# A change to a kernel

A Trainium2 kernel in raw Bass. Each change is traced through the code before it is run; then its result is given, and at the end why.

## The inputs

From the reference program:

~~~python
D_MODEL = 1024
BATCH = 1
SEQ = 512
DEPTH = 2
GRID_W = 64
CTX_LEN = 256
ROPE_THETA = 10000.0
RMS_EPS = 1e-6
GLA_HEADS = 4
GLA_DK = 64
GLA_DV = 128
GLA_RANK = 16
GLA_TAU = 16.0
GLA_CHUNK = 64
SWA_HEADS = 8
SWA_KV_HEADS = 2
SWA_HD = 64
WINDOW = 128
SWA_BLOCK = WINDOW
MLA_HEADS = 8
MLA_Q_RANK = 512
MLA_KV_RANK = 256
MLA_NOPE = 128
MLA_ROPE = 64
MLA_V = 128
MLA_BLOCK = 128
MLA_SCALE = (MLA_NOPE + MLA_ROPE) ** -0.5
N_EXPERTS = 64
TOP_K = 8
N_GROUPS = 8
TOPK_GROUPS = 4
D_EXPERT = 256
D_SHARED = 256
ROUTED_SCALE = 2.5
MOE_BLOCK = 128
EVEN_SPLITS = (GLA_HEADS * GLA_DK, GLA_HEADS * GLA_DK, GLA_HEADS * GLA_DV, GLA_HEADS * GLA_DV, GLA_RANK, GLA_RANK, SWA_HEADS * SWA_HD, SWA_KV_HEADS * SWA_HD, SWA_KV_HEADS * SWA_HD)
EVEN_IN = sum(EVEN_SPLITS)
EVEN_OUT = GLA_HEADS * GLA_DV + SWA_HEADS * SWA_HD
ODD_SPLITS = (MLA_Q_RANK, MLA_KV_RANK, MLA_ROPE)
ODD_IN = sum(ODD_SPLITS)
ODD_OUT = MLA_HEADS * MLA_V
N_EVEN = (DEPTH + 1) // 2
N_ODD = DEPTH // 2
~~~

The reference program's inputs, by name, type and shape:

~~~text
x: float32 [1, 512, 1024]
c: float32 [1, 1024]
ctx: float32 [1, 256, 1024]
c_ctx: float32 [1024]
w_mod: float32 [2, 1024, 6144]
b_mod: float32 [2, 6144]
g_mix_pre: float32 [2, 1024]
g_mix_post: float32 [2, 1024]
g_ffn_pre: float32 [2, 1024]
g_ffn_post: float32 [2, 1024]
w_in_e: float32 [1, 1024, 2336]
gla_wa2: float32 [1, 2, 16, 256]
gla_ba: float32 [1, 2, 256]
gla_norm: float32 [1, 128]
swa_sink: float32 [1, 8]
w_out_e: float32 [1, 1024, 1024]
w_in_o: float32 [1, 1024, 832]
mla_q_norm: float32 [1, 512]
mla_kv_norm: float32 [1, 256]
w_uq: float32 [1, 512, 1536]
w_ukv: float32 [1, 256, 2048]
w_out_o: float32 [1, 1024, 1024]
w_router: float32 [2, 1024, 64]
b_router: float32 [2, 64]
w_exp_gate: float32 [2, 64, 1024, 256]
w_exp_up: float32 [2, 64, 1024, 256]
w_exp_down: float32 [2, 64, 256, 1024]
w_sh_gate: float32 [2, 1024, 256]
w_sh_up: float32 [2, 1024, 256]
w_sh_down: float32 [2, 256, 1024]
~~~

## The kernel

This version passes the check below. Parts that the changes do not touch are left out, as marked.

~~~python
from contextlib import ExitStack
import numpy as np
import concourse.bass as bass
from concourse import mybir
F32 = mybir.dt.float32
I32 = mybir.dt.int32
ALU = mybir.AluOpType
ACT = mybir.ActivationFunctionType
AX = mybir.AxisListType.X
P = 128
D = 1024
KD = D // P
NCTX, NLAT = 256, 512
T = NCTX + NLAT
NT = T // P
CT = NCTX // P
DEPTH = 2
EPS = 1e-6
GH, GDK, GDV, GRANK, GTAU = 4, 64, 128, 16, 16.0
SH, SKV, SHD, WIN = 8, 2, 64, 128
MH, MQR, MKR, MN, MR, MV = 8, 512, 256, 128, 64, 128
# ... lines 22 to 47 left out
class Phase:
# ... lines 49 to 58 left out
    def sb(self, name, shape, dt=F32):
        return self.stack.enter_context(self.nc.sbuf_tensor(self.tag + name, shape, dt))
    def ps(self, name, shape, dt=F32):
        return self.stack.enter_context(self.nc.psum_tensor(self.tag + name, shape, dt))
    def sem(self, name):
        s = self.nc.alloc_semaphore(self.tag + name)
        self.sems.append(s)
        return s
# ... lines 67 to 88 left out
def start(tr):
    nc, dr = tr.nc, tr.dram
    N = 2 * D // 512
    with Phase(nc) as ph:
# ... lines 93 to 103 left out
        with ph.block() as block:
            @block.sync
            def _(sp):
# ... lines 107 to 114 left out
                sp.dma_start(tr.ident[:], dr["c_ident"]).then_inc(h_loaded, 16)
# ... lines 116 to 166 left out
        self.tr, self.nc = tr, tr.nc
# ... lines 168 to 260 left out
def load_group(eng, tr, w, w_loaded, g):
    w_dram = tr.dram["w_in_e"][0].rearrange("(p k) n -> p k n", k=KD)
    a, b = EVEN_GROUPS[g]
    if g == 2:
        for i in range(2 * SKV):
            src = SK0 + (i // 2) * SHD
            eng.dma_start(w[0][:, :, i * SHD:(i + 1) * SHD], w_dram[:, :, src:src + SHD]).then_inc(w_loaded[0], 16)
# ... lines 268 to 270 left out
def even_project(tr, uT, qkT, aT, sqT, skT, v, gs, sv, spare, w, w_loaded):
    nc, dr = tr.nc, tr.dram
    HALF = T // 2
# ... lines 274 to 285 left out
    MC, MBUF, ABUF = 256, 5, 4
# ... lines 287 to 297 left out
    with Phase(nc) as ph:
# ... lines 299 to 303 left out
        part = [ph.sb(f"part{i}", [P, MC]) for i in range(ABUF)]
# ... lines 305 to 310 left out
        def target(kind, i, x):
            cols = slice(x * HALF, (x + 1) * HALF)
# ... lines 313 to 323 left out
        with ph.block() as block:
# ... lines 325 to 340 left out
            def _(pe):
                for n, (g, kind, i, x) in enumerate(jobs):
# ... lines 343 to 373 left out
                    if n == slots + 1:
                        pe.wait_ge(copied, 1)
                        nc.tensor.transpose(mturn[:], columns, tr.ident[:]).then_inc(mod_turned, 1)
# ... lines 377 to 406 left out
            def _(act):
                for n, (g, kind, i, x) in enumerate(jobs):
# ... lines 409 to 412 left out
                    if engines[n] == "act":
                        dst, m, cnt = target(kind, i, x)
                        act.wait_ge(product, n + 1)
                        nc.scalar.activation(dst, bank[n % NB][0:m, 0:cnt], ACT.Silu if kind == "g" else ACT.Copy) \
# ... lines 417 to 423 stand in the diff
        wa = ph.sb("wa", [2 * GRANK, 2, GH * GDK])
        ba = ph.sb("ba", [P, 4])
        reset = ph.sb("reset", [P, T])
        mid, total = ph.sb("mid", [P, 4, NT]), ph.sb("total", [P, 4, NT])
        low = [ph.ps(f"low{i}", [P, 512]) for i in range(8)]
        loaded, cleared, logits = ph.sem("wa2_loaded"), ph.sem("cleared"), ph.sem("logits")
        split, absed, exped, logged = ph.sem("z_split"), ph.sem("absed"), ph.sem("exped"), ph.sem("logged")
        decay, summed, mids = ph.sem("decay_done"), ph.sem("summed"), ph.sem("mids_done")
        relative, carried = ph.sem("relative_done"), ph.sem("carry_summed")
        factor_q, factor_k, carry_done = ph.sem("factor_q"), ph.sem("factor_k"), ph.sem("carry_done")
        products = ph.sem("products_done")
        with ph.block() as block:
            @block.sync
            def _(sp):
                sp.wait_ge(cleared, 1)
                for d in range(2):
                    sp.dma_start(wa[d * GRANK:(d + 1) * GRANK, d, :], dr["gla_wa2"][0, d]).then_inc(loaded, 16)
                    sp.dma_start(ba[:, 2 * d:2 * d + 2], dr["gla_ba"][0, d].rearrange("(j p) -> p j", p=P),
# ... lines 442 to 444 left out
            def _(pe):
                pe.wait_ge(loaded, 64)
                for x in range(4):
                    for hf in range(2):
                        mm = nc.tensor.matmul(low[2 * x + hf][:, 0:HALF], wa[:, x // 2, (x % 2) * P:(x % 2 + 1) * P],
                                              aT[:, hf * HALF:(hf + 1) * HALF], start=True, stop=True)
                    mm.then_inc(logits, 1)
            @block.vector
            def _(dve):
# ... lines 454 to 458 left out
                for x in range(4):
                    dve.wait_ge(absed, 2 * x + 2)
                    for hf in range(2):
                        cols = slice(hf * HALF, (hf + 1) * HALF)
# ... lines 463 to 467 left out
                for x in range(4):
                    dve.wait_ge(logged, x + 1)
                    nc.vector.tensor_tensor(kb[:, x, :], kb[:, x, :], qa[:, x, :], ALU.subtract).then_inc(decay, 1)
# ... lines 471 to 488 left out
                for d in range(2):
                    for a, b in zip(ORDER[d], ORDER[d][1:]):
                        xs = slice(2 * d, 2 * d + 2)
                        nc.vector.tensor_tensor(carry[:, d, b, :], mid[:, xs, b], mid[:, xs, a], ALU.subtract) \
# ... lines 493 to 496 left out
                        nc.vector.tensor_tensor(carry[:, d, b, :], carry[:, d, b, :], total[:, xs, tot], ALU.add) \
                            .then_inc(carried, 1)
                        n += 1
                for x in range(4):
                    dve.wait_ge(factor_q, x + 1)
                    nc.vector.scalar_tensor_tensor(qa[:, x, :], qkT[:, x % 2, :], float(GDK ** -0.5), qa[:, x, :],
# ... lines 503 to 508 stand in the diff
                        .then_inc(products, 1)
            @block.scalar
            def _(act):
                act.wait_ge(loaded, 64)
                for x in range(4):
                    act.wait_ge(logits, x + 1)
                    for hf in range(2):
                        nc.scalar.activation(qa[:, x, hf * HALF:(hf + 1) * HALF], low[2 * x + hf][:, 0:HALF],
                                             ACT.Abs, bias=ba[:, x:x + 1]).then_inc(absed, 1)
                for x in range(4):
                    act.wait_ge(absed, 2 * x + 2)
                    nc.scalar.activation(qa[:, x, :], qa[:, x, :], ACT.Exp, scale=-1.0).then_inc(exped, 1)
                for x in range(4):
                    act.wait_ge(exped, x + 1)
                    nc.scalar.activation(qa[:, x, :], qa[:, x, :], ACT.Ln, bias=tr.ones[:, 0:1]).then_inc(logged, 1)
                for x in range(4):
                    act.wait_ge(relative, x + 2)
                    nc.scalar.activation(qa[:, x, :], kb[:, x, :], ACT.Exp, scale=1.0 / GTAU).then_inc(factor_q, 1)
                    act.wait_ge(factor_q, x + 1)
                    nc.scalar.activation(kb[:, x, :], kb[:, x, :], ACT.Exp, scale=-1.0 / GTAU).then_inc(factor_k, 1)
                act.wait_ge(carried, 4 * (NT - 1))
                for d in range(2):
                    b = ORDER[d][0]
                    for lo, hi in ((0, b), (b + 1, NT)):
# ... lines 533 to 542 stand in the diff
        turned, placed, gained = ph.sem("keys_turned"), ph.sem("keys_placed"), ph.sem("gained")
        added, state = ph.sem("gain_added"), ph.sem("state_done")
        with ph.block() as block:
            @block.sync
            def _(sp):
                load_ahead(sp)
            @block.tensor
            def _(pe):
                def turn_keys(c):
                    if c >= 2:
                        pe.wait_ge(placed, c - 1)
                    for x in range(4):
                        mm = nc.tensor.transpose(turn[c % 2][:, x, :], kb[:, x, c * P:(c + 1) * P], tr.ident[:])
                    mm.then_inc(turned, 1)
                turn_keys(0)
                for c in range(NT):
# ... lines 559 to 561 left out
                    for x in range(4):
                        for i in range(2):
                            head = 2 * (x % 2) + i
                            mm = nc.tensor.matmul(gain[c][i * GDK:(i + 1) * GDK, x, :],
                                                  kbt[:, c, x, i * GDK:(i + 1) * GDK],
                                                  v[:, c, head * GDV:(head + 1) * GDV], start=True, stop=True)
                    mm.then_inc(gained, 1)
            @block.scalar
            def _(act):
# ... lines 571 to 576 stand in the diff
                for s in range(NT - 1):
                    for d in range(2):
                        a, b = ORDER[d][s], ORDER[d][s + 1]
# ... lines 580 to 602 stand in the diff
        modulation = ModulationEnd(tr, ph)
        with ph.block() as block:
            @block.sync
            def _(sp):
                sp.dma_start(mask[:], dr["c_causal"]).then_inc(loaded, 16)
                sp.dma_start(norm[:], dr["gla_norm"].to_broadcast([P, GDV])).then_inc(loaded, 16)
                modulation.sync(sp)
            @block.tensor
            def _(pe):
# ... lines 612 to 661 stand in the diff
                    dve.wait_ge(squared, c + 1)
                    nc.vector.reduce_sum(ss[:, c, :], sq[:], AX).then_inc(reduced, 1)
                    if c == 2:
                        modulation.vector(dve)
# ... lines 666 to 668 left out
                for c in range(NT):
                    o = cat[:, c, 0:GH * GDV].rearrange("p (h e) -> p h e", h=GH)
                    nc.vector.tensor_tensor(o, o, rs[:, c, :].unsqueeze(2).to_broadcast([P, GH, GDV]), ALU.mult) \
                        .then_inc(normed, 1)
                for c in range(NT):
                    o = cat[:, c, 0:GH * GDV]
                    dve.wait_ge(normed, c + 1)
                    dve.wait_ge(gated, c + 1)
                    nc.vector.tensor_tensor(o, o, gs[:, c, :], ALU.mult)
            @block.scalar
# ... lines 679 to 687 stand in the diff
            def _(pool):
                pool.wait_ge(loaded, 32)
                for c in range(NT):
                    g = gs[:, c, :].rearrange("p (h e) -> p h e", h=GH)
                    nc.gpsimd.tensor_tensor(g, g, norm[:].unsqueeze(1).to_broadcast([P, GH, GDV]), ALU.mult) \
                        .then_inc(gated, 1)
def rotate(tr, parts):
    nc, dr = tr.nc, tr.dram
    N = len(parts)
    with Phase(nc) as ph:
        rope = ph.sb("rope", [P, 2, NLAT])
        swap = ph.sb("swap", [P, P])
        part = ph.sb("part", [P, 2, NLAT])
# ... lines 701 to 703 left out
        with ph.block() as block:
# ... lines 705 to 722 left out
            def _(dve):
                dve.wait_ge(loaded, 32)
                for n, x in enumerate(parts):
# ... lines 726 to 732 left out
                    nc.vector.tensor_tensor(x, x, part[:, n % 2, :], ALU.add).then_inc(rotated, 1)
def window_attention(tr, sqT, skT, sv, cat):
    nc, dr = tr.nc, tr.dram
    NK = NCTX + 3 * P
# ... lines 737 to 742 left out
    with Phase(nc) as ph:
        s = [ph.sb(f"s{i}", [P, SH, NK]) for i in range(2)]
        pT = ph.sb("pT", [P, CT + 3, SH, P])
        mask = ph.sb("mask", [P, 2, NK])
        sink = ph.sb("sink", [P, SH])
        top, m, nm = ph.sb("top", [P, NT, SH]), ph.sb("m", [P, NT, SH]), ph.sb("nm", [P, NT, SH])
        es, total, den = ph.sb("es", [P, NT, SH]), ph.sb("total", [P, NT, SH]), ph.sb("den", [P, NT, SH])
# ... lines 750 to 763 stand in the diff
            n = before(t + 1) - before(t)
            for i in range(max(SH, n + LAG)):
                yield (i if i < SH and t + 1 < NT else None), (before(t) + i - LAG if LAG <= i < n + LAG else None)
        with ph.block() as block:
            @block.sync
            def _(sp):
                sp.dma_start(mask[:], dr["c_band"]).then_inc(loaded, 16)
                sp.dma_start(sink[:], dr["swa_sink"].to_broadcast([P, SH])).then_inc(loaded, 16)
            @block.tensor
            def _(pe):
                def score(t, head):
                    near = keys(t)[0][CT:]
                    n = t * SH + head
                    if n >= 2:
                        pe.wait_ge(masked, n - 1)
# ... lines 779 to 785 left out
                    mm.then_inc(scored, 1)
                def turn_quad(n):
                    t, b, q = quads[n]
                    pe.wait_ge(probs, SH * t + 4 * (q + 1))
                    if n >= 2:
                        pe.wait_ge((placed_v, placed_a)[n % 2], n // 2)
                    for i in range(4):
                        mm = nc.tensor.transpose(turn[n % 2][:, i, :], s[t % 2][:, 4 * q + i, b * P:(b + 1) * P],
                                                 tr.ident[:])
                    mm.then_inc(turned, 1)
                def values(t):
# ... lines 797 to 820 stand in the diff
                def mask_scores(t, head):
                    nk = len(keys(t)[0]) * P
                    n = t * SH + head
                    dve.wait_ge(scored, n + 1)
                    if t >= 2:
                        dve.wait_ge(turned, before(t - 1))
                    nc.vector.tensor_tensor_reduce(s[t % 2][:, head, 0:nk], raw[n % 2][:, NCTX:NCTX + nk],
                                                   mask[:, keys(t)[1], 0:nk], 1.0, NEG, ALU.add, ALU.max,
                                                   top[:, t, head:head + 1]).then_inc(masked, 1)
                def maxima(t):
                    dve.wait_ge(masked, SH * (t + 1))
# ... lines 832 to 836 left out
                def place(n):
                    t, b, q = quads[n]
                    if t >= 1:
                        dve.wait_ge(attended, t)
                    dve.wait_ge(turned, n + 1)
                    nc.vector.tensor_copy(pT[:, b, 4 * q:4 * q + 4, :], turn[0][:]).then_inc(placed_v, 1)
                def norm(t):
                    dve.wait_ge(sinks, t + 1)
                    dve.wait_ge(probs, SH * (t + 1))
                    nc.vector.tensor_tensor(den[:, t, :], total[:, t, :], es[:, t, :], ALU.add).then_inc(summed, 1)
# ... lines 847 to 868 stand in the diff
                    nk = len(keys(t)[0]) * P
                    act.wait_ge(negated, t + 1)
                    for head in range(SH):
                        nc.scalar.activation(s[t % 2][:, head, 0:nk], s[t % 2][:, head, 0:nk], ACT.Exp,
                                             bias=nm[:, t, head:head + 1], scale=scale,
                                             accum_out=total[:, t, head:head + 1]).then_inc(probs, 1)
                    act.wait_ge(diff, t + 1)
                    nc.scalar.activation(es[:, t, :], ed[:, t, :], ACT.Exp).then_inc(sinks, 1)
                def place(t):
                    for n in range(before(t), before(t + 1)):
                        if n % 2 == 1:
                            _, b, q = quads[n]
                            if t >= 1:
# ... lines 882 to 892 stand in the diff
        def sb(name, shape):
            return st.enter_context(nc.sbuf_tensor(name, shape, F32))
        cat = sb("cat_e", [P, NT, D])
        with ExitStack() as st:
            early, aT = sb("early", [P, 3, NT * GH * GDV]), sb("aT", [2 * GRANK, T])
            qkT = early[:, 0, :].rearrange("p (x t) -> p x t", x=4)
            v, gs = (early[:, i, :].rearrange("p (t n) -> p t n", t=NT) for i in (1, 2))
            with ExitStack() as st:
                sqT, skT = sb("sqT", [P, SH // 2, T]), sb("skT", [P, SKV, T])
                sv = sb("sv", [P, NT, SKV * SHD])
                with ExitStack() as st:
                    uT, w = sb("uT_e", [P, KD, T]), [sb(f"w_in_e{i}", [P, KD, SK0 - A0]) for i in range(2)]
                    w_loaded = [nc.alloc_semaphore(f"w_in_e_loaded{i}") for i in range(2)]
                    def load_ahead(sp):
                        for g in range(2):
                            load_group(sp, tr, w, w_loaded, g)
                    norm_transpose(tr, layer, uT, load_ahead)
                    even_project(tr, uT, qkT, aT, sqT, skT, v, gs, sv, cat, w, w_loaded)
                rotate(tr, [sqT[:, i, NCTX:T] for i in range(SH // 2)] + [skT[:, i, NCTX:T] for i in range(SKV)])
                window_attention(tr, sqT, skT, sv, cat)
            with ExitStack() as late:
                w_out = late.enter_context(nc.sbuf_tensor("w_out_e", [P, KD, D], F32))
# ... lines 915 to 925 stand in the diff
    return tr.mod_row[layer, i, s:s + 1, :].to_broadcast([P, D])
def mix_out(tr, layer, cat, vT, tiles, w, w_loaded):
    nc = tr.nc
    n_t = len(tiles)
    kinds = [0, 1] if tiles[0] < CT else [0]
    with Phase(nc) as ph:
# ... lines 932 to 947 left out
        with ph.block() as block:
# ... lines 949 to 994 left out
            def _(act):
                def place_cat(n):
# ... lines 997 to 999 left out
                    nc.scalar.copy(cT[n % 2][:, 4:8, :], cb[1][:]).then_inc(cat_a, 1)
# ... lines 1001 to 1007 left out
                def place_v(n):
                    act.wait_ge(v_turned, 2 * n + 2)
                    nc.scalar.copy(vT[:, tiles[n], 4:8, :], vb[1][:]).then_inc(v_a, 1)
# ... lines 1011 to 1072 left out
def route(tr, layer, vT, picks, tiles, ring, xg, gu_landed, down_landed):
    nc, dr = tr.nc, tr.dram
    n_t = len(tiles)
    with Phase(nc) as ph:
        wr = ph.sb("wr", [P, KD, NE])
        bias = ph.sb("bias", [P, NE])
        before, name = ph.sb("before", [P, P]), ph.sb("name", [P, NT, TOPK])
        iota, repeat = ph.sb("iota", [P, P]), ph.sb("repeat", [P, QUADS, P])
        quad, row_of = ph.sb("quad", [P, 1]), ph.sb("row_of", [P, 1])
# ... lines 1082 to 1096 left out
        both, rounds, shares, ends, starts, share_ends, one32 = \
            (ph.sb(x, C) for x in ("both", "rounds", "shares", "ends", "starts", "share_ends", "one32"))
# ... lines 1099 to 1113 left out
        HALF = n_t // 2
# ... lines 1115 to 1124 left out
        by_expert, lT_read, logits, scored = (ph.sem(x) for x in ("by_expert", "logits_read", "logits", "scored"))
# ... lines 1126 to 1130 left out
        with ph.block() as block:
            @block.sync
            def _(sp):
                sp.dma_start(wr[:], dr["w_router"][layer].rearrange("(p k) e -> p k e", k=KD)).then_inc(loaded, 16)
                sp.dma_start(bias[:], dr["b_router"][layer:layer + 1].to_broadcast([P, NE])).then_inc(loaded, 16)
# ... lines 1136 to 1138 left out
                sp.dma_start(quad[:], dr["c_quad"]).then_inc(tabled, 16)
# ... lines 1140 to 1188 left out
            def _(act):
                act.wait_ge(logits, 1)
                nc.scalar.activation(score[:].rearrange("p (s n) e -> p s (n e)", s=2), lg[:, :, 0:HALF * NE],
                                     ACT.Sigmoid).then_inc(scored, 1)
# ... lines 1193 to 1197 left out
            def _(dve):
# ... lines 1199 to 1211 left out
                dve.wait_ge(scored, 1)
# ... lines 1213 to 1380 left out
def experts(tr, layer, cat, ring, xg, picks, tiles, gu_landed, down_landed):
# ... lines 1382 to 1390 left out
    with Phase(nc) as ph:
# ... lines 1392 to 1410 left out
        seen, all_stored = ph.sem("index_seen"), ph.sem("all_stored")
# ... lines 1412 to 1422 left out
        added, squared, rooted = ph.sem("added"), ph.sem("squared"), ph.sem("rooted")
# ... lines 1424 to 1444 left out
        with ph.block() as block:
            @block.sync
            def _(sp):
                y = tr.rows_y.rearrange("(t p k) n -> t p k n", p=P, k=TOPK)
                sp.wait_ge(all_stored, 2)
                for j, (n, k) in enumerate(seq):
                    if j >= BUFS:
                        sp.wait_ge(added, j - BUFS + 1)
# ... lines 1453 to 1527 left out
            def _(pe):
# ... lines 1529 to 1565 left out
                def down_split(q, g, slot, n, small):
# ... lines 1567 to 1569 left out
                    for half in range(2):
                        cols = slice(half * 512, (half + 1) * 512)
# ... lines 1572 to 1623 left out
                def down(n):
                    pe.wait_ge(s_h_placed, n + 1)
                    if n == 1:
                        steps = last_block(pe) + 1
                        pe.wait_ge(y_v, steps)
                        pe.wait_ge(y_a, steps)
# ... lines 1630 to 1644 left out
            def _(act):
# ... lines 1646 to 1648 left out
                def read_y(q, g, n16):
# ... lines 1650 to 1652 left out
                    nc.scalar.copy(ys[q][:, 512:D], yb[1]).then_inc(y_a, 1)
# ... lines 1654 to 1694 left out
                def read_gate_up(n):
# ... lines 1696 to 1699 left out
                    nc.scalar.copy(s_up[n % 2][:], gu[n % 2][:, DE:2 * DE]).then_inc(s_gu_read, 1)
                def place_hidden(n):
# ... lines 1702 to 1704 left out
                    nc.scalar.copy(s_hT[n % 2][:], hb[:]).then_inc(s_h_placed, 1)
# ... lines 1706 to 1744 left out
            def _(dve):
# ... lines 1746 to 1810 left out
                for j, (n, k) in enumerate(seq):
                    ft = f[n % HELD]
                    dve.wait_ge(fetched[j % BUFS], 16 * (j // BUFS + 1))
                    if k:
                        dve.wait_ge(added, j - 1)
                    if k == 0:
                        if n >= HELD:
                            dve.wait_ge(scaled, n - HELD + 1)
                        nc.vector.tensor_scalar(ft, got[j % BUFS], tr.w8[:, n, k:k + 1], None, ALU.mult) \
                            .then_inc(added, 1)
                    else:
                        nc.vector.scalar_tensor_tensor(ft, got[j % BUFS], tr.w8[:, n, k:k + 1], ft,
                                                       ALU.mult, ALU.add).then_inc(added, 1)
                    if k == TOPK - 1 and n % 2:
                        for i in (n - 1, n):
                            fi = f[i % HELD]
                            dve.wait_ge(added, j + i - n + 1)
                            dve.wait_ge(s_y_placed, i + 1)
                            nc.vector.tensor_tensor(fi, fi, cat[:, tiles[i], :], ALU.add).then_inc(shared_added, 1)
# ... lines 1830 to 1866 left out
def odd_project(tr, uT, cqT, ckvT, krT, w, w_loaded, load_ahead):
    nc, dr = tr.nc, tr.dram
    HALF = T // 2
    KQ, KK = MQR // P, MKR // P
    with Phase(nc) as ph:
# ... lines 1872 to 1876 left out
        qb = [ph.ps(f"qb{i}", [P, MQR]) for i in range(2)]
        kb = [ph.ps(f"kb{i}", [P, 512]) for i in range(2)]
# ... lines 1879 to 1971 left out
def latent_up(tr, cqT, ckvT, qnT, qrT, knT, v, wn, wr, q_loaded):
    nc, dr = tr.nc, tr.dram
    HALF = T // 2
    KQ, KK = MQR // P, MKR // P
# ... lines 1976 to 1980 left out
    with Phase(nc) as ph:
# ... lines 1982 to 1994 left out
        with ph.block() as block:
# ... lines 1996 to 2000 left out
            def _(pe):
                pe.wait_ge(q_loaded, 32 * KQ)
                for n, (kind, i, x) in enumerate(jobs):
# ... lines 2004 to 2009 left out
                    ks = KQ if kind in ("qn", "qr") else KK
# ... lines 2011 to 2030 left out
            def _(act):
                for n, job in enumerate(jobs):
                    if engines[n] == "act":
                        dst, cnt = target(*job)
                        act.wait_ge(product, n + 1)
                        nc.scalar.copy(dst, bank[n % NB][:, 0:cnt]).then_inc(read_act, 1)
def latent_attention(tr, qnT, qrT, knT, krT, v, cat, load_ahead):
    nc = tr.nc
    QT = NLAT // P
    N = QT * MH
    with Phase(nc) as ph:
        p = [ph.sb(f"p{i}", [P, T]) for i in range(2)]
        pT = [ph.sb(f"pT{i}", [P, NT, P]) for i in range(2)]
        m, nm = ph.sb("m", [P, N]), ph.sb("nm", [P, N])
        total, rden = ph.sb("total", [P, N]), ph.sb("rden", [P, N])
# ... lines 2046 to 2048 left out
        scored, maxed, negated, probs = ph.sem("scored"), ph.sem("maxed"), ph.sem("negated"), ph.sem("probs_ready")
        turned, placed_v, placed_a = ph.sem("turned"), ph.sem("placed_v"), ph.sem("placed_a")
        attended, inverted, normed = ph.sem("attended"), ph.sem("inverted"), ph.sem("normed")
        with ph.block() as block:
# ... lines 2053 to 2056 left out
            def _(pe):
                def scores(n):
# ... lines 2059 to 2061 left out
                    cols = slice(qt * P, (qt + 1) * P)
# ... lines 2063 to 2067 left out
                    mm.then_inc(scored, 1)
# ... lines 2069 to 2077 left out
                def values(n):
# ... lines 2079 to 2082 left out
                    if n % 4 == 0 and g >= 2:
                        pe.wait_ge(normed, g - 1)
# ... lines 2085 to 2087 left out
                    mm.then_inc(attended, 1)
# ... lines 2089 to 2097 left out
            def _(dve):
                def top(n):
                    dve.wait_ge(scored, n + 1)
# ... lines 2101 to 2104 left out
                def norm(g):
                    dve.wait_ge(probs, 4 * g + 4)
                    nc.vector.reciprocal(rden[:, 4 * g:4 * g + 4], total[:, 4 * g:4 * g + 4]).then_inc(inverted, 1)
                    dve.wait_ge(inverted, g + 1)
                    dve.wait_ge(attended, 4 * g + 4)
                    qt, q = divmod(g, 2)
                    nc.vector.tensor_tensor(
                        cat[:, CT + qt, q * 512:(q + 1) * 512].rearrange("p (h e) -> p h e", h=4), op[g % 2][:],
                        rden[:, 4 * g:4 * g + 4].unsqueeze(2).to_broadcast([P, 4, MV]), ALU.mult).then_inc(normed, 1)
                top(0)
                for n in range(N):
# ... lines 2116 to 2118 left out
                    if n >= 2:
                        dve.wait_ge(attended, n - 1)
# ... lines 2121 to 2140 left out
def odd_mixer(tr, layer):
    nc = tr.nc
    with ExitStack() as st:
        def sb(name, shape):
            return st.enter_context(nc.sbuf_tensor(name, shape, F32))
        cat = sb("cat_o", [P, NT, D])
        with ExitStack() as st:
# ... lines 2148 to 2150 left out
            spare = cat[:].rearrange("p t n -> p (t n)")
            KQ = MQR // P
            wn = spare[:, 0:KQ * MH * MN].rearrange("p (k h n) -> p k h n", k=KQ, h=MH)
            wr = spare[:, KQ * MH * MN:KQ * MH * (MN + MR)].rearrange("p (k h n) -> p k h n", k=KQ, h=MH)
            with ExitStack() as st:
                qnT, qrT = sb("qnT", [P, MH, NLAT]), sb("qrT", [P, MH // 2, NLAT])
                knT, krT, v = sb("knT", [P, MH, T]), sb("krT", [P, T]), sb("v_o", [P, NT, MH * MV])
                with ExitStack() as st:
                    cqT, ckvT = sb("cqT", [P, MQR // P, NLAT]), sb("ckvT", [P, MKR // P, T])
                    with nc.sbuf_tensor("uT_o", [P, KD, T], F32) as uT:
# ... lines 2161 to 2169 left out
def build(nc, dram, out):
    tr = Trunk(nc, dram, out)
    with ExitStack() as st:
        def sb(name, shape, dt=F32):
            return st.enter_context(nc.sbuf_tensor(name, shape, dt))
        Phase.opened = 0
        tr.h = sb("h", [P, NT, D])
        tr.slot_pair = sb("slot_pair", [P, MAXBLK + 8], I32)
        tr.slot_row, tr.blocks = sb("slot_row", [P, QUADS, MAXBLK + 8], I32), sb("blocks", [1, TABLE], I32)
        tr.w8 = sb("w8", [P, NT, TOPK])
        tr.pre_scale, tr.pre_shift = sb("pre_scale", [P, DEPTH, KD, 2]), sb("pre_shift", [P, DEPTH, KD, 2])
        tr.silu_c = sb("silu_c", [P, KD, 2])
        tr.h_ss, tr.h_rs = sb("h_ss", [P, NT]), sb("h_rs", [P, NT])
        tr.ident, tr.ones, tr.eps = sb("ident", [P, P]), sb("ones", [P, P]), sb("eps", [P, 1])
        tr.mod_raw = nc.dram_tensor("mod_raw", [DEPTH, 2, 6 * D], F32)
        tr.mod_row = nc.dram_tensor("mod_row", [DEPTH, 4, 2, D], F32)
        tr.rows_x = nc.dram_tensor("rows_x", [T, D], F32)
        tr.rows_y = nc.dram_tensor("rows_y", [T * TOPK, D], F32)
# ... lines 2188 to 2246 left out
~~~

## The check

Each version is built for the chip and then run in the instruction-level simulator with its race detector on. The run must end, and the outputs must be finite and agree with the reference within bounds. A version can fail by a data race, a semaphore race, a deadlock, NaN or inf, wrong values, a read of memory that it has not written, or a refusal by the build. The simulator fills memory that was never written with NaN and refuses most reads of bytes that still belong to an earlier tile. The race detector takes semaphore waits and drains, with what follows from them, as order. Queue order serves between TensorE's matmuls and transposes, except in the row-tile case below; on another engine it does not order a compute instruction's write after an earlier compute instruction's read, whatever the distance. It also counts as data races, when nothing orders them, two engines on one PSUM bank and 32-partition quadrant, reads included; two matmuls from different row tiles of one tiling mode into one bank and quadrant; and two Pool instructions in which different Q7 cores both read or both write the same 16 partitions, the cores being counted from each operand's start partition. A wait on an engine's compute instruction covers its earlier compute instructions. Most reads of SBUF or PSUM bytes last written under another tensor's name are refused, padding included.

## Change 1, to the kernel above

~~~diff
--- before.py
+++ after.py
@@ -417,7 +417,7 @@
                             .then_inc(read_act, 1)
 ORDER = [list(range(NT)), list(range(CT))[::-1] + list(range(CT, NT))[::-1]]
 MID = P // 2 - 1
-def gla_decays(tr, qkT, aT, qa, kb, carry):
+def gla_decays(tr, qkT, aT, qa, kb, carry, qb, sm):
     nc, dr = tr.nc, tr.dram
     HALF = T // 2
     with Phase(nc) as ph:
@@ -503,6 +503,10 @@
                                                    ALU.mult, ALU.mult).then_inc(products, 1)
             @block.gpsimd
             def _(pool):
+                for i in range(2):
+                    other = slice((1 - i) * GDK, (2 - i) * GDK)
+                    nc.gpsimd.memset(qb[other, :, :, i, :], 0.0)
+                    nc.gpsimd.memset(sm[other, :, :, i, :], 0.0)
                 for x in range(4):
                     pool.wait_ge(factor_k, x + 1)
                     nc.gpsimd.tensor_tensor(kb[:, x, :], kb[:, x, :], qkT[:, 2 + x % 2, :], ALU.mult) \
@@ -533,10 +537,10 @@
                         if lo < hi:
                             nc.scalar.activation(carry[:, d, lo:hi, :], carry[:, d, lo:hi, :], ACT.Exp,
                                                  scale=1.0 / GTAU).then_inc(carry_done, 1)
-def gla_states(tr, kb, v, carry, sm, load_ahead):
+def gla_states(tr, spare, qa, qb, kb, v, carry, sm, load_ahead):
     nc = tr.nc
     with Phase(nc) as ph:
-        kbt = ph.sb("kbt", [P, NT, 4, P])
+        kbt = spare.rearrange("p (c x i) -> p c x i", c=NT, x=4)
         t = ph.sb("t", [P, 2, 2, GDV])
         turn = [ph.ps(f"turn{i}", [P, 4, P]) for i in range(2)]
         gain = [ph.ps(f"gain{i}", [P, 4, GDV]) for i in range(NT)]
@@ -571,6 +575,10 @@
                 for c in range(NT):
                     act.wait_ge(turned, c + 1)
                     nc.scalar.copy(kbt[:, c, :, :], turn[c % 2][:]).then_inc(placed, 1)
+                for x in range(4):
+                    for i in range(2):
+                        r = slice(i * GDK, (i + 1) * GDK)
+                        nc.scalar.copy(qb[r, x, :, i, :], qa[r, x, :].rearrange("p (c i) -> p c i", i=P))
             @block.vector
             def _(dve):
                 dve.wait_ge(gained, NT)
@@ -580,23 +588,30 @@
                         xs = slice(2 * d, 2 * d + 2)
                         g = gain[a][:, xs, :]
                         if s:
-                            dve.wait_ge(state, 2 * (s - 1) + d + 1)
-                            nc.vector.tensor_tensor(t[:, d], sm[:, a, xs, :], g, ALU.add).then_inc(added, 1)
-                            dve.wait_ge(added, 2 * (s - 1) + d + 1)
+                            dve.wait_ge(state, 2 * (2 * (s - 1) + d + 1))
+                            for i in range(2):
+                                r = slice(i * GDK, (i + 1) * GDK)
+                                nc.vector.tensor_tensor(t[r, d], sm[r, a, xs, i, :], g[r], ALU.add).then_inc(added, 1)
+                            dve.wait_ge(added, 2 * (2 * (s - 1) + d + 1))
                             g = t[:, d]
                         f = carry[:, d, b, :].unsqueeze(2).to_broadcast([P, 2, GDV])
-                        nc.vector.tensor_tensor(sm[:, b, xs, :], g, f, ALU.mult).then_inc(state, 1)
-def gla_outputs(tr, qa, kb, v, sm, gs, cat):
+                        for i in range(2):
+                            r = slice(i * GDK, (i + 1) * GDK)
+                            nc.vector.tensor_tensor(sm[r, b, xs, i, :], g[r], f[r], ALU.mult).then_inc(state, 1)
+def gla_outputs(tr, spare, qa, qb, kb, v, sm, gs, cat):
     nc, dr = tr.nc, tr.dram
     with Phase(nc) as ph:
-        st = [[ph.sb(f"st{i}{d}", [P, GH, P]) for d in range(2)] for i in range(2)]
+        st = [ph.sb(f"st{i}", [P, GH, P]) for i in range(2)]
+        parts = spare[:, 0:4 * GH * P].rearrange("p (m h n) -> p m h n", m=4, n=P)
+        part = [[parts[:, 2 * i + d] for d in range(2)] for i in range(2)]
         norm = ph.sb("norm", [P, GDV])
         mask = ph.sb("mask", [P, 2, P])
         sq = ph.sb("sq", [P, GH, GDV])
         ss, rt, rs = ph.sb("ss", [P, NT, GH]), ph.sb("rt", [P, NT, GH]), ph.sb("rs", [P, NT, GH])
         sc = [[ph.ps(f"sc{i}{d}", [P, GH, P]) for d in range(2)] for i in range(2)]
-        op = [[ph.ps(f"o{i}{d}", [P, 2, GDV]) for d in range(2)] for i in range(2)]
+        op = [ph.ps(f"o{i}", [P, GH, GDV]) for i in range(2)]
         loaded, scored, masked = ph.sem("loaded"), ph.sem("scored"), ph.sem("masked")
+        joined = ph.sem("joined")
         out_done, out_read, squared = ph.sem("out_done"), ph.sem("out_read"), ph.sem("squared")
         reduced, rooted, inverted = ph.sem("reduced"), ph.sem("rooted"), ph.sem("inverted")
         gated, normed = ph.sem("gated"), ph.sem("normed")
@@ -612,50 +627,50 @@
                 def scores(c):
                     if c >= 2:
                         pe.wait_ge(masked, 2 * (c - 1))
-                    for i in range(2):
-                        r, cols = slice(i * GDK, (i + 1) * GDK), slice(c * P, (c + 1) * P)
-                        for x in range(4):
-                            mm = nc.tensor.matmul(sc[c % 2][i][:, x, :], kb[r, x, cols], qa[r, x, cols],
-                                                  start=True, stop=True)
+                    for d in range(2):
+                        for j in range(2):
+                            x = 2 * d + j
+                            mm = nc.tensor.matmul(sc[c % 2][d][:, 2 * j:2 * j + 2, :], kb[:, x, c * P:(c + 1) * P],
+                                                  qb[:, x, c, :, :], start=True, stop=True)
                         mm.then_inc(scored, 1)
+                def outputs(c):
+                    if c >= 2:
+                        pe.wait_ge(out_read, c - 1)
+                    own = [d for d in range(2) if c != ORDER[d][0]]
+                    for j in range(2):
+                        for d in own:
+                            x = 2 * d + j
+                            nc.tensor.matmul(op[c % 2][:, 2 * j:2 * j + 2, :], qa[:, x, c * P:(c + 1) * P], sm[:, c, x, :, :],
+                                             start=(d == own[0]), stop=False)
+                    pe.wait_ge(joined, c + 1)
+                    for head in range(GH):
+                        mm = nc.tensor.matmul(op[c % 2][:, head, :], st[c % 2][:, head, :],
+                                              v[:, c, head * GDV:(head + 1) * GDV], start=False, stop=True)
+                    mm.then_inc(out_done, 1)
                 scores(0)
                 for c in range(NT):
                     if c + 1 < NT:
                         scores(c + 1)
-                    pe.wait_ge(masked, 2 * (c + 1))
-                    if c >= 2:
-                        pe.wait_ge(out_read, 2 * (c - 1))
-                    cols = slice(c * P, (c + 1) * P)
-                    for head in range(GH):
-                        r = slice((head % 2) * GDK, (head % 2 + 1) * GDK)
-                        terms = []
-                        for d in range(2):
-                            terms.append((st[c % 2][head % 2][:, 2 * d + head // 2, :], v[:, c, head * GDV:(head + 1) * GDV]))
-                            if c != ORDER[d][0]:
-                                x = 2 * d + head // 2
-                                terms.append((qa[r, x, cols], sm[r, c, x, :]))
-                        for n, (a, b) in enumerate(terms):
-                            mm = nc.tensor.matmul(op[c % 2][head % 2][:, head // 2, :], a, b, start=(n == 0),
-                                                  stop=(n == len(terms) - 1))
-                    mm.then_inc(out_done, 1)
+                    outputs(c)
             @block.vector
             def _(dve):
                 dve.wait_ge(loaded, 32)
                 def mask_scores(c):
+                    for d in range(2):
+                        dve.wait_ge(scored, 2 * c + d + 1)
+                        nc.vector.tensor_tensor(part[c % 2][d], sc[c % 2][d][:],
+                                                mask[:, d, :].unsqueeze(1).to_broadcast([P, GH, P]), ALU.mult) \
+                            .then_inc(masked, 1)
                     if c >= 2:
                         dve.wait_ge(out_done, c - 1)
-                    for i in range(2):
-                        dve.wait_ge(scored, 2 * c + i + 1)
-                        nc.vector.tensor_tensor(st[c % 2][i][:].rearrange("p (d j) n -> p d j n", d=2),
-                                                sc[c % 2][i][:].rearrange("p (d j) n -> p d j n", d=2),
-                                                mask[:].unsqueeze(2).to_broadcast([P, 2, 2, P]), ALU.mult) \
-                            .then_inc(masked, 1)
+                    dve.wait_ge(masked, 2 * (c + 1))
+                    nc.vector.tensor_tensor(st[c % 2][:], part[c % 2][0], part[c % 2][1], ALU.add).then_inc(joined, 1)
                 mask_scores(0)
                 for c in range(NT):
                     if c + 1 < NT:
                         mask_scores(c + 1)
                     o = cat[:, c, 0:GH * GDV].rearrange("p (h e) -> p h e", h=GH)
-                    dve.wait_ge(out_read, 2 * (c + 1))
+                    dve.wait_ge(out_read, c + 1)
                     if c:
                         dve.wait_ge(reduced, c)
                     nc.vector.tensor_tensor(sq[:], o, o, ALU.mult).then_inc(squared, 1)
@@ -679,9 +694,7 @@
             def _(act):
                 for c in range(NT):
                     act.wait_ge(out_done, c + 1)
-                    o = cat[:, c, 0:GH * GDV].rearrange("p (j i e) -> p i j e", i=2, e=GDV)
-                    for i in range(2):
-                        nc.scalar.copy(o[:, i], op[c % 2][i][:]).then_inc(out_read, 1)
+                    nc.scalar.copy(cat[:, c, 0:GH * GDV].rearrange("p (h e) -> p h e", h=GH), op[c % 2][:]).then_inc(out_read, 1)
                 act.wait_ge(reduced, NT)
                 nc.scalar.activation(rt[:], ss[:], ACT.Sqrt, bias=tr.eps[:, 0:1], scale=1.0 / GDV).then_inc(rooted, 1)
             @block.gpsimd
@@ -750,14 +763,16 @@
         rden, ed = ph.sb("rden", [P, NT, SH]), ph.sb("ed", [P, NT, SH])
         raw = [ph.ps(f"raw{i}", [P, 1024]) for i in range(2)]
         turn = [ph.ps(f"turn{i}", [P, 4, P]) for i in range(2)]
-        op = [ph.ps(f"op{i}", [P, SH, SHD]) for i in range(2)]
+        ot, op = ph.ps("ot", [P, SH // SKV, P]), ph.ps("op", [P, SH // SKV, SKV, SHD])
+        oT = ph.sb("oT", [P, SH // SKV, P])
         loaded, scored, masked = ph.sem("loaded"), ph.sem("scored"), ph.sem("masked")
         maxed, negated, probs = ph.sem("maxed"), ph.sem("negated"), ph.sem("probs_ready")
         diff, sinks, summed, inverted = ph.sem("diff"), ph.sem("sinks"), ph.sem("summed"), ph.sem("inverted")
         turned, placed_v, placed_a = ph.sem("turned"), ph.sem("placed_v"), ph.sem("placed_a")
         attended, normed = ph.sem("attended"), ph.sem("normed")
+        o_placed, o_turned = ph.sem("o_placed"), ph.sem("o_turned")
         quads = [(t, b, q) for t in range(NT) for q in range(2) for b in range(len(keys(t)[0]))]
-        LAG = 2
+        LAG, BACK = 2, 5
         def before(t):
             return sum(2 * len(keys(i)[0]) for i in range(t))
         def steps(t):
@@ -797,24 +812,33 @@
                     ks = keys(t)[0]
                     pe.wait_ge(placed_v, before(t + 1) // 2)
                     pe.wait_ge(placed_a, before(t + 1) // 2)
-                    if t >= 2:
-                        pe.wait_ge(normed, t - 1)
-                    for head in range(SH):
-                        g = head // (SH // SKV)
-                        for b, j in enumerate(ks):
-                            mm = nc.tensor.matmul(op[t % 2][:, head, :], pT[:, b, head, :],
-                                                  sv[:, j, g * SHD:(g + 1) * SHD],
+                    if t:
+                        pe.wait_ge(o_placed, t)
+                    for b, j in enumerate(ks):
+                        for g in range(SKV):
+                            mm = nc.tensor.matmul(ot[g * SHD:(g + 1) * SHD, :, :], sv[:, j, g * SHD:(g + 1) * SHD],
+                                                  pT[:, b, g * (SH // SKV):(g + 1) * (SH // SKV), :],
                                                   start=(b == 0), stop=(b == len(ks) - 1))
                     mm.then_inc(attended, 1)
+                def turn_back(t):
+                    pe.wait_ge(o_placed, t + 1)
+                    if t:
+                        pe.wait_ge(normed, t)
+                    for i in range(SH // SKV):
+                        mm = nc.tensor.transpose(op[:, i, :, :].rearrange("p g e -> p (g e)"), oT[:, i, :], tr.ident[:])
+                    mm.then_inc(o_turned, 1)
                 for head in range(SH):
                     score(0, head)
                 for t in range(NT):
-                    for head, quad in steps(t):
+                    for i, (head, quad) in enumerate(steps(t)):
                         if head is not None:
                             score(t + 1, head)
                         if quad is not None:
                             turn_quad(quad)
+                        if t and i == BACK:
+                            turn_back(t - 1)
                     values(t)
+                turn_back(NT - 1)
             @block.vector
             def _(dve):
                 dve.wait_ge(loaded, 32)
@@ -847,22 +871,27 @@
                     dve.wait_ge(summed, t + 1)
                     nc.vector.reciprocal(rden[:, t, :], den[:, t, :]).then_inc(inverted, 1)
                     dve.wait_ge(inverted, t + 1)
-                    dve.wait_ge(attended, t + 1)
-                    nc.vector.tensor_tensor(cat[:, t, GH * GDV:D].rearrange("p (h e) -> p h e", h=SH), op[t % 2][:],
-                                            rden[:, t, :].unsqueeze(2).to_broadcast([P, SH, SHD]), ALU.mult) \
-                        .then_inc(normed, 1)
+                    dve.wait_ge(o_turned, t + 1)
+                    for g in range(SKV):
+                        heads = slice(g * (SH // SKV), (g + 1) * (SH // SKV))
+                        mul = nc.vector.tensor_tensor(
+                            cat[:, t, GH * GDV:D].rearrange("p (h e) -> p h e", h=SH)[:, heads, :], op[:, :, g, :],
+                            rden[:, t, heads].unsqueeze(2).to_broadcast([P, SH // SKV, SHD]), ALU.mult)
+                    mul.then_inc(normed, 1)
                 for head in range(SH):
                     mask_scores(0, head)
                 maxima(0)
                 for t in range(NT):
-                    for head, quad in steps(t):
+                    for i, (head, quad) in enumerate(steps(t)):
                         if head is not None:
                             mask_scores(t + 1, head)
                             if head == SH - 1:
                                 maxima(t + 1)
                         if quad is not None and quad % 2 == 0:
                             place(quad)
-                    norm(t)
+                        if t and i == BACK:
+                            norm(t - 1)
+                norm(NT - 1)
             @block.scalar
             def _(act):
                 def exps(t):
@@ -882,11 +911,17 @@
                                 act.wait_ge(attended, t)
                             act.wait_ge(turned, n + 1)
                             nc.scalar.copy(pT[:, b, 4 * q:4 * q + 4, :], turn[1][:]).then_inc(placed_a, 1)
+                def place_o(t):
+                    act.wait_ge(attended, t + 1)
+                    if t:
+                        act.wait_ge(o_turned, t)
+                    nc.scalar.copy(oT[:], ot[:]).then_inc(o_placed, 1)
                 exps(0)
                 for t in range(NT):
                     place(t)
                     if t + 1 < NT:
                         exps(t + 1)
+                    place_o(t)
 def even_mixer(tr, layer):
     nc = tr.nc
     with ExitStack() as st:
@@ -915,11 +950,12 @@
                 out_loaded = nc.alloc_semaphore("w_out_e_loaded")
                 with ExitStack() as st:
                     qa, kb = sb("qa", [P, 4, T]), sb("kb", [P, 4, T])
-                    carry, sm = sb("carry", [P, 2, NT, 2]), sb("sm", [P, NT, 4, GDV])
-                    gla_decays(tr, qkT, aT, qa, kb, carry)
-                    gla_states(tr, kb, v, carry, sm, lambda sp: sp.dma_start(
+                    carry, sm = sb("carry", [P, 2, NT, 2]), sb("sm", [P, NT, 4, 2, GDV])
+                    qb = sb("qb", [P, 4, NT, 2, P])
+                    gla_decays(tr, qkT, aT, qa, kb, carry, qb, sm)
+                    gla_states(tr, early[:, 0, :], qa, qb, kb, v, carry, sm, lambda sp: sp.dma_start(
                         w_out[:], tr.dram["w_out_e"][0].rearrange("(p k) n -> p k n", k=KD)).then_inc(out_loaded, 16))
-                    gla_outputs(tr, qa, kb, v, sm, gs, cat)
+                    gla_outputs(tr, early[:, 0, :], qa, qb, kb, v, sm, gs, cat)
                 mix_out(tr, layer, cat, tile_major(cat), list(range(NT)), w_out[:], out_loaded)
         feed_forward(tr, layer, cat, list(range(NT)))
 def mod_vector(tr, layer, i, s):
~~~

### Trace

1. The hunks, in order.
- `gla_decays` gains `qb`, `sm`; Pool memsets the off-diagonal halves `qb[other,:,:,i,:]`, `sm[other,:,:,i,:]`.
- `gla_states`: `kbt` becomes a view of `early[:,0,:]`; ScalarE copies `qa` into the diagonal halves of `qb`; state updates split by partition half; `state` and `added` waits doubled.
- `gla_outputs`: `st` one tile per parity, `part` views of `spare`, `op` becomes two [P,4,128] PSUM tiles, new `joined`; `scores` uses full-K matmuls; new `outputs(c)`; `out_read` counts one per chunk.
- `window_attention`: `ot`, `op` single PSUM tiles, SBUF `oT`, semaphores `o_placed`, `o_turned`, `BACK = 5`, `turn_back`, `place_o`, delayed `norm`.
- `even_mixer`: `sm` doubles, `qb` is new.

2. SBUF space, per partition. `sm` grows from 12,288 to 24,576 B and `qb` adds 4·6·2·128·4 = 24,576 B. Known residents: `h` 24,576, `cat_e` 24,576, `early` 36,864, `aT` 3,072, `w_out_e` 32,768, `qa` and `kb` 24,576, `sm` and `qb` 49,152, together 195,584 B. `ident` and `ones` add 1,024. `gla_outputs` adds `st` 4,096, `norm` 512, `mask` 1,024, `sq` 2,048, 288 for `ss/rt/rs`: 204,576 B, against about 212,992. `MAXBLK`, `QUADS`, `TABLE` and `ModulationEnd` are left out, so the total cannot be closed. The printed part leaves about 8 KiB.

3. Memsets. They start at partition 64 or 0 over 64 partitions, all in SBUF. Consecutive memsets write different tensors or disjoint halves, so no 16 partitions are shared. The later Pool work touches `kb` and `qkT` only. The readers sit in later phases; the end of `Phase` is left out, and no printed line contradicts a barrier there.

4. `kbt` and `part`. `early[:,0,:]` holds 6·512 = 3,072 elements and `kbt` needs 6·4·128 = 3,072. The bytes stay under the name `early`, and `qkT` is last read in `gla_decays`. `parts` takes 2,048 elements. `part[c%2][d]` is written before the add reads it, behind `dve.wait_ge(masked, 2 * (c + 1))`. Is the rewrite at c+2 ordered after the add at c? VectorE waits `scored >= 2(c+2)+1` first; `scores(c+2)` follows `outputs(c)` on PE, which waited `joined >= c+1`. The wait instruction holds the PE queue, so that chain carries the order.

5. `gla_states` counts. Each (s,d) now increments `state` twice: s=0 gives 2, 4; s=1, d=0 waits 2, the writes of `sm[:, 1]`. At s=4, d=1 it waits 2·(6+1+1) = 16, the end of (3,1). `added` matches likewise. The rewrite of `t[r,d]` follows the `state` wait covering its earlier reader. `g[r]` and `f[r]` start on the same partition as the output, and at most one input is in PSUM. The diagonal of `sm` for c = `ORDER[d][0]` is never written, and `own` skips it.

6. `scores(c)`. Output `sc[..][d][:, 2j:2j+2, :]` is 256 columns; K is 128 with the other head zeroed in `qb`, so head 2j+i comes out at index 2j+i. Each matmul is a whole group. `mask[:, d, :]` now applies per bank d, and `st` is the sum of both directions. PSUM: four `sc` banks and two `op` banks.

7. `outputs(c)`, flags. `op[c%2]` is 4·128 fp32 = 2,048 B per partition, one bank, with M = 128 covering all four quadrants. `ORDER` is [0..5] and [1,0,5,4,3,2]. For c=0, `own = [1]`:
- j=0: `start=(d == own[0])` is true; it clears the bank's bits, writes columns 0–255 and sets their bits.
- j=1: `start` is true again; columns 256–511 are written.
Does the second start spare the first group? The Trainium skill, page "PSUM — Partial Sum Buffer", states that a first matmul clears the written-bits of the whole 2 KiB bank on the quadrants it writes, and that a later matmul without the flag overwrites where the bit is clear. So after j=1, columns 0–255 hold data with clear bits.

8. The head loop follows with `start=False`. Heads 0 and 1 write columns 0–127 and 128–255, find clear bits and overwrite the `qa @ sm` term. Heads 2 and 3 find set bits and add. For c=1, `own = [0]`, the same. For c=3 and c=5, `own = [0,1]`: j=0 accumulates both directions, j=1 d=0 starts and clears, and heads 0 and 1 lose both terms. The removed code finished each head's group before the next start in that bank. Heads 0 and 1 therefore lose the state carried between chunks on every chunk, on every schedule. The values are finite, since every column is written. The state comes from whole neighbouring chunks of 128 tokens, decayed by exp(·/16), so the error is not a rounding effect, and the later per-head normalisation does not restore it.

9. Synchronisation of `gla_outputs`. The removed PE wait on `masked` is replaced by `joined >= c+1`. `op` reuse waits `out_read >= c-1`, now one increment per chunk, six in all; VectorE waits `out_read >= c+1`, at most 6. The `st` rewrite waits `out_done >= c-1`. `sc` reuse waits `masked >= 2(c-1)`. Cycle test: PE runs scores(0), scores(1), outputs(0) needing `joined` 1 from mask_scores(0); mask_scores(2) needs `out_done` 1 and scores(2), both reachable. These waits can all be met.

10. `values(t)`. `ot` is one bank; g=0 writes partitions 0–63, g=1 writes 64–127, N = 512. The two groups interleave, but each start clears only its own two quadrants, and the same PSUM page calls groups in different quadrants independent. Both operands start at partition 0, so these are column tiles of one row tile. Banks: `raw` 4, `turn` 2, `ot` 1, `op` 1, eight in all.

11. `turn_back` and `norm`. `oT[:, i, :]` is [(g e), token]; its transpose gives `op[:, i, g, e]`, head 4g+i, which `heads` matches. `ot` is rewritten after `o_placed >= t`; `oT` after `o_turned >= t`; `op` after `normed >= t`. `steps` yields at least `SH` = 8 items, so i = 5 always occurs.

12. Deadlock test. `turn_back(0)` at t=1, i=5 needs `place_o(0)`, which follows `exps(1)`; that needs `maxima(1)`, issued in the t=0 loop. `norm(0)` needs `o_turned` 1. PE before that point runs score(2,5), needing `masked >= 20`, head 3, issued earlier on VectorE, and quads placed after `attended >= 1`. At t=5, `place_o(5)` needs `o_turned` 5, given at i=5, then `turn_back(5)` and `norm(5)` close the run. Each wait finds its producer.

13. Weighing. The races and cycles examined close on printed waits. Space is tight and unprovable from the printed lines, with margin in what can be summed; a refusal there would come first but is only possible. The second `start=True` into the bank of `op[c % 2]` is certain, and the simulator follows the written-bits. The run should end with finite outputs that differ from the reference: wrong values are expected.

Verdict before the run: it gives wrong values (chance of passing: 5 in 100).

### Result

The version failed with a data race.

~~~text
RaceCondition: Serialization hazard (Pool instruction with Q7 core 0 writing SBUF partitions 64-79 then Pool instruction with Q7 core 4 writing SBUF partitions 64-79): the earlier instruction is Pool instruction #53 and engine Pool is only synchronized with Pool instructions through #51 when the current instruction issues; two Q7 cores both reading, or both writing, the same 16 SBUF partitions at the same time can corrupt data and hang the Pool engine (seen on trn2 hardware). Make the Pool engine wait for the earlier instruction's completion before it issues the current one.
Earlier instruction:
I-3362 :  PL Memset out=[dt.float32@sm_set+393216:[[6144, 64], [256, 24], [1, 128]]] mode=Const constant=0 
Current instruction:
I-3366 :  PL TensorTensor wait:S[p6_factor_k]>=1 out=[dt.float32@kb_set:[[3072, 128], [1, 768]]] in=[dt.float32@kb_set:[[3072, 128], [1, 768]], dt.float32@early_set+1536:[[9216, 128], [1, 768]]] op=AluOpType.mult  update:S[p6_products_done]++1
~~~

## Trying a fix

Pool #53, I-3362, is the `sm` memset at `i = 0`: offset 393216 = 64 · 6144, so it starts at partition 64 and core 0 writes 64-79. I-3366 is the first `tensor_tensor` into `kb[:, x, :]`; it starts at 0, so core 4 writes 64-79. Its `factor_k` wait orders ScalarE's work, not the memsets, and Pool is synchronised only through #51. The added memsets with `other` = 64-128 set this off; the `qb` one has the same shape. All four must finish before the products, hence a counted wait there. The memsets among themselves share no partitions. Separately, steps 7 and 8 rightly find that the second `start=True` in `outputs` clears bits that heads 0 and 1 need; each pair must finish before the next start.

~~~diff
--- before.py
+++ after.py
@@ -432,5 +432,5 @@
         relative, carried = ph.sem("relative_done"), ph.sem("carry_summed")
         factor_q, factor_k, carry_done = ph.sem("factor_q"), ph.sem("factor_k"), ph.sem("carry_done")
-        products = ph.sem("products_done")
+        products, zeroed = ph.sem("products_done"), ph.sem("zeroed")
         with ph.block() as block:
             @block.sync
@@ -506,6 +506,7 @@
                 for i in range(2):
                     other = slice((1 - i) * GDK, (2 - i) * GDK)
-                    nc.gpsimd.memset(qb[other, :, :, i, :], 0.0)
-                    nc.gpsimd.memset(sm[other, :, :, i, :], 0.0)
+                    nc.gpsimd.memset(qb[other, :, :, i, :], 0.0).then_inc(zeroed, 1)
+                    nc.gpsimd.memset(sm[other, :, :, i, :], 0.0).then_inc(zeroed, 1)
+                pool.wait_ge(zeroed, 4)
                 for x in range(4):
                     pool.wait_ge(factor_k, x + 1)
@@ -643,8 +644,8 @@
                             nc.tensor.matmul(op[c % 2][:, 2 * j:2 * j + 2, :], qa[:, x, c * P:(c + 1) * P], sm[:, c, x, :, :],
                                              start=(d == own[0]), stop=False)
-                    pe.wait_ge(joined, c + 1)
-                    for head in range(GH):
-                        mm = nc.tensor.matmul(op[c % 2][:, head, :], st[c % 2][:, head, :],
-                                              v[:, c, head * GDV:(head + 1) * GDV], start=False, stop=True)
+                        pe.wait_ge(joined, c + 1)
+                        for head in (2 * j, 2 * j + 1):
+                            mm = nc.tensor.matmul(op[c % 2][:, head, :], st[c % 2][:, head, :],
+                                                  v[:, c, head * GDV:(head + 1) * GDV], start=False, stop=True)
                     mm.then_inc(out_done, 1)
                 scores(0)
~~~

Four increments meet `zeroed >= 4`, so every memset completes before the first product, and no engine has to act for Pool to pass. In `outputs`, heads 2j and 2j+1 now add to their state term before the next start clears the bank; the `joined` wait keeps its count and its producer still needs nothing from this chunk's outputs. One semaphore is added and no space. What remains is a fault in window attention or in left-out lines that the race hid. Chance of passing: 85 in 100.

The patched version stopped with an error in the simulator.

~~~text
RuntimeError: I-3707: start=False matmul into p8_o0 outside an open accumulation group in that PSUM bank (none started, already stopped, or the data belongs to another group): missing start=True?
~~~

### A second try, on top of the first

The race is gone; the first try's patch fell short in `outputs`. I-3707 names `p8_o0`, so `op[0]`, and a `start=False` matmul with no group open in its bank. For c=0 and j=0 the state matmul over columns 0-255 starts a group and has `stop=False`. Head 0 joins it but carries `stop=True` from the change's line, closing the bank's group; head 1, in columns 128-255 of the same group, then arrives after the stop. So I-3707 is likely head 1 of chunk 0. The first try's pairing ordered the starts but kept a stop on each head. One group spans both heads, so a repair has to stop on its last matmul only, the odd head. Splitting the wide state matmul per head would also serve, but would undo part of the change.

~~~diff
--- before.py
+++ after.py
@@ -647,5 +647,6 @@
                         for head in (2 * j, 2 * j + 1):
                             mm = nc.tensor.matmul(op[c % 2][:, head, :], st[c % 2][:, head, :],
-                                                  v[:, c, head * GDV:(head + 1) * GDV], start=False, stop=True)
+                                                  v[:, c, head * GDV:(head + 1) * GDV], start=False,
+                                                  stop=(head % 2 == 1))
                     mm.then_inc(out_done, 1)
                 scores(0)
~~~

Each pair now has one start, on its first state matmul, and one stop, on head 2j+1; both heads add inside the open group, and the second pair starts only after the first has stopped. ScalarE still reads after `out_done`, behind both stops. No count or space changes. The remaining risk is that the group rule wants the stop to cover head 2j's columns too, or that window attention hides a later fault. Chance of passing: 87 in 100.

The patched version passed the check.

The run shows no race, group refusal or wrong value on the paths and inputs that it ran; the patched version was not run on a chip. The two tries together cure the race and keep the state terms of heads 0 and 1. The second try's own lines change only the stop flags: they meet the simulator's group rule and change nothing that a chip does. The second state pair now waits behind `joined`, which gives up an overlap. "The memsets among themselves share no partitions" is false: those of one i share 64, on equal cores. "All four must finish" is too: those of i=1 start at 0. No run tested the start order alone.

## Why change 1 failed

The deciding rule comes from the message and the stated check: two unordered Pool instructions race when different Q7 cores both read or both write the same 16 partitions, cores counted from the operand's start, whatever the tensor. In the original kernel the multiply's printed Pool neighbours in this block all started at partition 0.

The second rule comes from the second run and is the simulator's: a `start=False` matmul like those here needs a group open in its PSUM bank and quadrants, and a stop on any member here closes it. The removed code ended each head's group in its own columns before the next start.

The message reports corruption and hangs on trn2, and the Trainium skill, page "GPSIMD Engine Reference", agrees that consecutive Pool instructions are no barrier between cores. On a chip the stop flag has no observable effect, as the skill's page "PSUM — Partial Sum Buffer" states; there the order of the starts decides.

The trace in hindsight. Step 3 went wrong: "Consecutive memsets write different tensors or disjoint halves, so no 16 partitions are shared. The later Pool work touches `kb` and `qkT` only." The sentence on the later Pool work is true but settles nothing, since the step assumed that different tensors cannot conflict. The `qb` and `sm` memsets of one i do share 64 partitions, harmlessly, on equal cores. Comparing the start partition of `other` at i=0 with that of `kb[:, x, :]`, and noting that `factor_k` covers no memset, would have shown the race. Step 13's "The races and cycles examined close on printed waits" is therefore false too, and so is its forecast that "The run should end with finite outputs".

The second fault of steps 7 and 8 agrees with the PSUM page, but its wrong values were not run. With the race gone the failing version would still not have reached them: even if nothing stopped it sooner, its heads carry `start=False, stop=True` one after another in one bank, the pattern that the second run refused. The steps followed the bits and not the open group. The patched version keeps each pair of heads in one group, from its own start to a stop on the odd head, before the next start in that bank.

To carry over. When a Pool instruction is added, compare its operands with those of every unordered Pool instruction before and after it by start partition and partition range, not by tensor name. If two operands that are both read or both written overlap in partitions and different cores serve the same 16 partitions, because the starts differ, look for an order through the earlier instruction's completion. Where several matmuls add into one PSUM bank, check also that each group has one start, one stop on its last matmul, and no other start between them in the same bank and quadrants. The two groups of `ot` in `values` interleave in one bank, and may, since they lie in different quadrants.
